# Threshold of the overflow path in the mixture-of-experts stage

A Trainium2 kernel in raw Bass, reviewed for correctness before it was run.

## The reference

~~~python
import math
import jax, jax.numpy as jnp
from jax import lax
import numpy as np
D_MODEL = 1024
BATCH = 1
SEQ = 256
DEPTH = 1
D_CONV = D_MODEL // 2
CONV_WIDTH = 31
N_RNN_HEADS = 4
RNN_HEAD_DIM = 128
D_RNN = N_RNN_HEADS * RNN_HEAD_DIM
RNN_CHUNK = 64
N_ATT_HEADS = 8
D_LATENT = 128
ATT_HEAD_DIM = 64
D_ATT = N_ATT_HEADS * ATT_HEAD_DIM
N_IDX_HEADS = 4
IDX_HEAD_DIM = 64
TOPK_MAX = 256
Q_BLOCK = 128
N_BUCKETS = 32
MAX_EXACT = N_BUCKETS // 2
MAX_DISTANCE = 128
N_EXPERTS = 32
TOPK_EXPERTS = 4
D_EXPERT = 256
D_SHARED = 256
ROUTE_SCALE = 2.5
MOE_BLOCK = 128
N_BRANCH = 3
DEEPNORM_ALPHA = (2 * DEPTH) ** 0.25
DEEPNORM_BETA = (8 * DEPTH) ** -0.25
LN_EPS = 1e-5
SPLITS = (2 * D_CONV,
          D_RNN, D_RNN, D_RNN, D_RNN,
          N_ATT_HEADS * D_LATENT, D_LATENT,
          N_IDX_HEADS * IDX_HEAD_DIM, IDX_HEAD_DIM, N_IDX_HEADS,
          N_BRANCH * D_MODEL)
N_IN = sum(SPLITS)
kernel_name = "hybrid_conv_hgrn2_dsa_moe_deepnorm"
def layer_norm(x, g, b):
    xf = x.astype(jnp.float32)
    mu = jnp.mean(xf, axis=-1, keepdims=True)
    var = jnp.mean(jnp.square(xf - mu), axis=-1, keepdims=True)
    return ((xf - mu) * lax.rsqrt(var + LN_EPS) * g.astype(jnp.float32) + b.astype(jnp.float32)).astype(x.dtype)
def rms_norm(x, g):
    xf = x.astype(jnp.float32)
    return xf * lax.rsqrt(jnp.mean(jnp.square(xf), axis=-1, keepdims=True) + LN_EPS) * g.astype(jnp.float32)
def t5_bucket(n):
    nf = jnp.maximum(n, 1).astype(jnp.float32)
    large = MAX_EXACT + (jnp.log(nf / MAX_EXACT) / math.log(MAX_DISTANCE / MAX_EXACT)
                         * (N_BUCKETS - MAX_EXACT)).astype(jnp.int32)
    large = jnp.minimum(large, N_BUCKETS - 1)
    return jnp.where(n < MAX_EXACT, n, large)
def conformer_conv(glu_in, dw, db, ln_g, ln_b, w_proj):
    a, gate = jnp.split(glu_in, 2, axis=-1)
    u = a * jax.nn.sigmoid(gate)
    u = lax.conv_general_dilated(u, dw[:, None, :], window_strides=(1,),
                                 padding=[(CONV_WIDTH - 1, 0)],
                                 dimension_numbers=('NWC', 'WIO', 'NWC'),
                                 feature_group_count=D_CONV) + db
    u = jax.nn.silu(layer_norm(u, ln_g, ln_b))
    return u @ w_proj
def hgrn2(q, fz, i, g, lb, norm_g, w_proj, out_dtype):
    B, S, _ = q.shape
    H, Dh, C = N_RNN_HEADS, RNN_HEAD_DIM, RNN_CHUNK
    nC = S // C
    fzf = fz.astype(jnp.float32)
    log_f = jnp.logaddexp(jnp.log(lb), jnp.log1p(-lb) + jax.nn.log_sigmoid(fzf))
    k = (1.0 - lb) * jax.nn.sigmoid(-fzf)
    def chunks(t):
        return t.astype(jnp.float32).reshape(B, nC, C, H, Dh).transpose(1, 0, 3, 2, 4)
    causal = jnp.tril(jnp.ones((C, C), dtype=bool))
    def step(state, inp):
        qc, kc, vc, lfc = inp
        A = jnp.cumsum(lfc, axis=2)
        o_inter = jnp.einsum('bhtd,bhde->bhte', qc * jnp.exp(A), state)
        rel = A[:, :, :, None, :] - A[:, :, None, :, :]
        decay = jnp.exp(jnp.where(causal[:, :, None], rel, -jnp.inf))
        P = jnp.einsum('bhtd,bhsd,bhtsd->bhts', qc, kc, decay)
        o = o_inter + jnp.einsum('bhts,bhse->bhte', P, vc)
        A_last = A[:, :, -1:, :]
        new_state = (jnp.exp(A_last[:, :, 0, :])[..., None] * state
                     + jnp.einsum('bhsd,bhse->bhde', kc * jnp.exp(A_last - A), vc))
        return new_state, o
    s0 = jnp.zeros((B, H, Dh, Dh), jnp.float32)
    _, o = lax.scan(step, s0, (chunks(q), chunks(k), chunks(i), chunks(log_f)))
    o = o.transpose(1, 0, 3, 2, 4).reshape(B, S, H, Dh)
    o = rms_norm(o, norm_g.reshape(H, Dh)) * jax.nn.sigmoid(g.astype(jnp.float32)).reshape(B, S, H, Dh)
    return o.reshape(B, S, D_RNN).astype(out_dtype) @ w_proj
def dsa_attention(q, c_raw, qi, ki, wi, kv_g, w_uv, rel_bias, w_proj, out_dtype):
    B, S, _ = q.shape
    H, DL = N_ATT_HEADS, D_LATENT
    K = min(TOPK_MAX, S // 4)
    nb = S // Q_BLOCK
    scale = DL ** -0.5
    q = q.astype(jnp.float32).reshape(B, S, H, DL)
    c = rms_norm(c_raw, kv_g)
    qi = qi.astype(jnp.float32).reshape(B, S, N_IDX_HEADS, IDX_HEAD_DIM)
    ki = ki.astype(jnp.float32)
    wi = wi.astype(jnp.float32)
    s_pos = jnp.arange(S)
    def blocks(t):
        return t.reshape(B, nb, Q_BLOCK, *t.shape[2:]).swapaxes(0, 1)
    def attend_block(inp):
        qb, qib, wb, t0 = inp
        t_pos = t0 + jnp.arange(Q_BLOCK)
        score = jnp.einsum('bth,bths->bts', wb, jax.nn.relu(jnp.einsum('bthd,bsd->bths', qib, ki)))
        score = jnp.where(s_pos[None, None, :] <= t_pos[None, :, None], score, -jnp.inf)
        _, sel = lax.top_k(score, K)
        c_sel = jax.vmap(lambda cb, ib: cb[ib])(c, sel)
        dist = t_pos[None, :, None] - sel
        bias = rel_bias[t5_bucket(jnp.maximum(dist, 0))]
        logits = jnp.einsum('bthc,btkc->bthk', qb, c_sel) * scale + bias.transpose(0, 1, 3, 2)
        logits = jnp.where((dist >= 0)[:, :, None, :], logits, -jnp.inf)
        p = jax.nn.softmax(logits, axis=-1)
        return jnp.einsum('bthk,btkc->bthc', p, c_sel)
    o = lax.map(attend_block, (blocks(q), blocks(qi), blocks(wi), jnp.arange(nb) * Q_BLOCK))
    o = o.swapaxes(0, 1).reshape(B, S, H, DL)
    o = jnp.einsum('bshc,hcv->bshv', o.astype(out_dtype), w_uv).reshape(B, S, D_ATT)
    return o @ w_proj
def moe(x, router_w, router_b, w_gu, w_dn, ws_gu, ws_dn):
    B, S, D = x.shape
    nb = S // MOE_BLOCK
    xc = x.reshape(B, nb, MOE_BLOCK, D).swapaxes(0, 1).reshape(nb, B * MOE_BLOCK, D)
    def expert_block(xb):
        scores = jax.nn.sigmoid((xb @ router_w).astype(jnp.float32))
        _, sel = lax.top_k(scores + router_b.astype(jnp.float32), TOPK_EXPERTS)
        w = jnp.take_along_axis(scores, sel, axis=-1)
        w = w / jnp.sum(w, axis=-1, keepdims=True) * ROUTE_SCALE
        gates = jnp.sum(jax.nn.one_hot(sel, N_EXPERTS, dtype=jnp.float32) * w[..., None], axis=1)
        a, u = jnp.split(jnp.einsum('td,edf->tef', xb, w_gu), 2, axis=-1)
        h = jax.nn.silu(a) * u * gates[..., None].astype(xb.dtype)
        routed = jnp.einsum('tef,efd->td', h, w_dn)
        a_s, u_s = jnp.split(xb @ ws_gu, 2, axis=-1)
        return routed + (jax.nn.silu(a_s) * u_s) @ ws_dn
    y = lax.map(expert_block, xc)
    return y.reshape(nb, B, MOE_BLOCK, D).swapaxes(0, 1).reshape(B, S, D)
def setup_inputs(seed: int = 0) -> dict:
    key = jax.random.key(seed)
    ks = jax.random.split(key, 32)
    f32 = jnp.float32
    def nrm(k, shape, scale):
        return jax.random.normal(k, shape, f32) * scale
    L, D, B = DEPTH, D_MODEL, DEEPNORM_BETA
    return {
        "x": nrm(ks[0], (BATCH, SEQ, D), 1.0),
        "ln_in_g": 1.0 + nrm(ks[1], (D,), 0.05),
        "ln_in_b": nrm(ks[2], (D,), 0.02),
        "w_in": nrm(ks[3], (L, D, N_IN), D ** -0.5),
        "b_in": nrm(ks[4], (L, N_IN), 0.02),
        "conv_dw": nrm(ks[5], (L, CONV_WIDTH, D_CONV), CONV_WIDTH ** -0.5),
        "conv_b": nrm(ks[6], (L, D_CONV), 0.02),
        "conv_ln_g": 1.0 + nrm(ks[7], (L, D_CONV), 0.05),
        "conv_ln_b": nrm(ks[8], (L, D_CONV), 0.02),
        "w_conv_proj": nrm(ks[9], (L, D_CONV, D), B * D_CONV ** -0.5),
        "hgrn_gamma": nrm(ks[10], (L, D_RNN), 0.5),
        "hgrn_norm_g": 1.0 + nrm(ks[11], (L, D_RNN), 0.05),
        "w_rnn_proj": nrm(ks[12], (L, D_RNN, D), B * D_RNN ** -0.5),
        "kv_norm_g": 1.0 + nrm(ks[13], (L, D_LATENT), 0.05),
        "w_uv": nrm(ks[14], (L, N_ATT_HEADS, D_LATENT, ATT_HEAD_DIM), B * D_LATENT ** -0.5),
        "w_att_proj": nrm(ks[15], (L, D_ATT, D), B * D_ATT ** -0.5),
        "rel_bias": nrm(ks[16], (N_BUCKETS, N_ATT_HEADS), 0.5),
        "w_out": nrm(ks[17], (L, D, D), B * D ** -0.5),
        "ln_mix_g": 1.0 + nrm(ks[18], (L, D), 0.05),
        "ln_mix_b": nrm(ks[19], (L, D), 0.02),
        "router_w": nrm(ks[20], (L, D, N_EXPERTS), D ** -0.5),
        "router_b": nrm(ks[21], (L, N_EXPERTS), 0.01),
        "w_expert_gu": nrm(ks[22], (L, N_EXPERTS, D, 2 * D_EXPERT), D ** -0.5),
        "w_expert_dn": nrm(ks[23], (L, N_EXPERTS, D_EXPERT, D), B * D_EXPERT ** -0.5),
        "w_shared_gu": nrm(ks[24], (L, D, 2 * D_SHARED), D ** -0.5),
        "w_shared_dn": nrm(ks[25], (L, D_SHARED, D), B * D_SHARED ** -0.5),
        "ln_ffn_g": 1.0 + nrm(ks[26], (L, D), 0.05),
        "ln_ffn_b": nrm(ks[27], (L, D), 0.02),
    }
def reference(x, ln_in_g, ln_in_b, w_in, b_in, conv_dw, conv_b, conv_ln_g, conv_ln_b, w_conv_proj,
              hgrn_gamma, hgrn_norm_g, w_rnn_proj, kv_norm_g, w_uv, w_att_proj, rel_bias, w_out,
              ln_mix_g, ln_mix_b, router_w, router_b, w_expert_gu, w_expert_dn, w_shared_gu,
              w_shared_dn, ln_ffn_g, ln_ffn_b):
    Bsz, S, D = x.shape
    split_points = [int(p) for p in np.cumsum(SPLITS)[:-1]]
    lb_all = jnp.cumsum(jax.nn.softmax(hgrn_gamma.astype(jnp.float32), axis=0), axis=0)
    lb_all = lb_all - lb_all[0]
    h = layer_norm(x, ln_in_g, ln_in_b)
    for l in range(DEPTH):
        proj = h @ w_in[l] + b_in[l]
        (conv_in, r_q, r_f, r_i, r_g, a_q, a_c, i_q, i_k, i_w, gate_in) = jnp.split(proj, split_points, axis=-1)
        y_conv = conformer_conv(conv_in, conv_dw[l], conv_b[l], conv_ln_g[l], conv_ln_b[l], w_conv_proj[l])
        y_rnn = hgrn2(r_q, r_f, r_i, r_g, lb_all[l], hgrn_norm_g[l], w_rnn_proj[l], h.dtype)
        y_att = dsa_attention(a_q, a_c, i_q, i_k, i_w, kv_norm_g[l], w_uv[l], rel_bias,
                              w_att_proj[l], h.dtype)
        g = jax.nn.sigmoid(gate_in).reshape(Bsz, S, N_BRANCH, D)
        merged = g[:, :, 0] * y_conv + g[:, :, 1] * y_rnn + g[:, :, 2] * y_att
        h = layer_norm(DEEPNORM_ALPHA * h + merged @ w_out[l], ln_mix_g[l], ln_mix_b[l])
        y_ffn = moe(h, router_w[l], router_b[l], w_expert_gu[l], w_expert_dn[l],
                    w_shared_gu[l], w_shared_dn[l])
        h = layer_norm(DEEPNORM_ALPHA * h + y_ffn, ln_ffn_g[l], ln_ffn_b[l])
    return h
_drawn_inputs = setup_inputs
def setup_inputs(seed=0):
    import zlib
    import numpy as np
    out = dict(_drawn_inputs(seed))
    spreads = {}
    factors = {'conv_b': 2.786,
     'conv_ln_b': 5.554,
     'hgrn_norm_g': 3.3,
     'kv_norm_g': 8.0,
     'ln_ffn_b': 3.12}
    for name, (base, spread) in spreads.items():
        noise = np.random.default_rng([zlib.crc32(name.encode()), seed]).standard_normal(out[name].shape)
        drawn = base * np.exp(spread * noise) if base else spread * noise
        out[name] = __import__('jax').numpy.asarray(drawn.astype(out[name].dtype))
    for name, factor in factors.items():
        out[name] = (out[name] * factor).astype(out[name].dtype)
    return out
~~~

## The kernel before

This version passed the check below.

Parts that the change does not touch are left out, as marked.

~~~python
import math
from contextlib import ExitStack
import concourse.bass as bass
from concourse import mybir
F32 = mybir.dt.float32
I32 = mybir.dt.int32
U8 = mybir.dt.uint8
ALU = mybir.AluOpType
ACT = mybir.ActivationFunctionType
AX = mybir.AxisListType
P = 128
D = 1024
SEQ = 256
TB = SEQ // P
KD = D // P
D_CONV = 512
TAPS = 31
TAPS_FIRST, TAPS_SECOND = 19, 23
NH_R = 4
NH_A = 8
NH_I = 4
D_IDX = 64
TOPK = 64
NBUCKET = 32
NDIST = 384
NE = 32
TOPE = 4
F_E = 256
ROUTE_SCALE = 2.5
ALPHA = 2.0 ** 0.25
EPS = 1e-5
CAP = 64
NPAIR = NE // 2
COL_RQ, COL_RF, COL_RI, COL_RG = 1024, 1536, 2048, 2560
COL_AQ, COL_IDX, COL_GATE = 3072, 4096, 4548
N_IDX_COLS = COL_GATE - COL_IDX
WSLOTS = 6
SLOT = 4096
BANNED = -3.0e38
TAKEN = -3.4e38
OFF = -1.0e30
TINY = 2.0 ** -60
POOL_F = 22912
HALVES = [1, 2, 4, 8, 16, 32, 64]
def build(nc, x, ln_in_g, ln_in_b, w_in, b_in, conv_dw, conv_b, conv_ln_g, conv_ln_b, w_conv_proj,
# ... lines 46 to 48 left out
    bias_by_dist = nc.dram_tensor("bias_by_dist", (NH_A, NDIST), F32, kind="Internal")
    bias_ap = bias_by_dist.ap()
    ctx = ExitStack()
    with ctx:
        def sb(name, shape, dt=F32):
            return ctx.enter_context(nc.sbuf_tensor(name, shape, dt))
        def sem(name):
            return ctx.enter_context(nc.semaphore(name))
# ... lines 57 to 69 left out
        def part(n):
            used[0] += n
            assert used[0] <= POOL_F, used
            return pool[:, used[0] - n:used[0]]
        gb_conv = part(2 * D + 160)
        gb = gb_conv[:, 0:2 * D].rearrange("p (a d) -> p a d", a=2)
        UW = SEQ + TAPS - 1
# ... lines 77 to 113 left out
        def hd(t, i):
            return t[:, i * SEQ:(i + 1) * SEQ]
        EXTRA = 6048
        extra_slots = [pool[:, EXTRA + SLOT * i:EXTRA + SLOT * (i + 1)] for i in range(3)]
        regions = {"late": [2208, EXTRA], "early": [EXTRA + 3 * SLOT, 21408], "biases": [21920, POOL_F]}
        def mpart(region, *shape):
# ... lines 120 to 124 left out
            if len(shape) == 2:
                return v.rearrange("p (a b) -> p a b", a=shape[0])
            if len(shape) == 3:
                return v.rearrange("p (a b c) -> p a b c", a=shape[0], b=shape[1])
            return v
        xT = mpart("late", KD, 2 * CAP)
        yo = mpart("late", D)
        hid_s = mpart("late", 2, SEQ)
        silu_s = mpart("late", 2, SEQ)
        rw = mpart("early", KD, NE)
        slot_of = [mpart("early", TB, 2 * CAP) for _ in range(3)]
        slot_gate = [mpart("early", TB, 2 * CAP) for _ in range(3)]
        hid = mpart("early", F_E)
        silu_e = mpart("early", F_E)
        hg = [mpart(region, 2 * F_E) for region in ("late", "early", "biases")]
        scores = mpart("biases", TB, NE)
        biased = mpart("biases", TB, NE)
        sel = mpart("biases", TB, NE)
        gate = mpart("biases", TB, NE)
        rank_in = mpart("biases", TB, NE)
        top8 = mpart("biases", TB, 8)
        wsum = mpart("biases", TB)
        rb = mpart("biases", NE)
        cmax = mpart("biases", 1)
        iota_c = mpart("late", CAP)
        g_over = mpart("early", TB, NE)
        count = sb("count", [1, 1], I32)
        ps = ctx.enter_context(nc.psum_tensor("ps", [P, 8, 512], F32))
        def banks(a, n=1):
            return ps[:, a:a + n, :].rearrange("p b n -> p (b n)")
        s_x = sem("x_loaded"); s_gb = sem("ln_in_params_loaded"); s_par = sem("param_rows_loaded"); s_rp = sem("other_small_params_loaded")
        s_con = sem("consts_loaded"); s_lm = sem("level_masks_loaded")
        s_w = [sem(f"weights_in_slot{i}") for i in range(WSLOTS + 3)]
        s_h = sem("h_ready"); s_hTp = sem("hT_in_psum"); s_hT = sem("hT_ready")
        s_prT = sem("params_in_psum"); s_pr = sem("params_ready")
        s_pin = sem("power_base_ready"); s_pout = sem("power_ready")
        s_bd = sem("bias_by_dist_ready"); s_bdd = sem("bias_by_dist_in_dram"); s_T = sem("dist_bias_loaded"); s_uvl = sem("value_weights_loaded")
        s_turn = sem("turn_done")
        s_free = [sem("bank0_free"), sem("bank1_free")]
        s_sig = sem("sigmoid_ready")
        s_cr = sem("c_ready"); s_cTp = sem("cT_in_psum"); s_cT = sem("cT_ready")
        s_qk = sem("indexer_qk_ready"); s_sc = sem("indexer_products_ready"); s_relu = sem("relu_ready")
        s_reluf = sem("relu_used")
        s_upad = sem("u_pad_ready"); s_u = sem("conv_input_ready")
        s_conv = sem("conv_ready"); s_mean = sem("conv_mean_ready"); s_sqr = sem("conv_squares_ready")
        s_cdg = sem("conv_rstd_diagonal"); s_csp = sem("conv_rstd_spread")
        s_cen = sem("conv_centred"); s_var = sem("conv_var_ready"); s_cn = sem("conv_normed")
        s_cT2 = sem("conv_silu_ready")
        s_aq = sem("att_q_ready"); s_lg = sem("logits_ready"); s_la = sem("logits_biased")
        s_ex = sem("exp_ready"); s_pn = sem("probs_ready"); s_pTp = sem("probsT_in_psum")
        s_pT = sem("probsT_ready"); s_oTp = sem("att_oT_in_psum"); s_oT = sem("att_oT_ready")
        s_uvp = sem("att_values_in_psum"); s_aT = sem("att_values_ready")
        s_rf = sem("forget_ready"); s_hp = sem("hgrn_prep_vector"); s_ha = sem("hgrn_prep_scalar")
        s_lbv = sem("lower_bound_vector"); s_lba = sem("lower_bound_scalar")
        s_rq = sem("rnn_q_ready"); s_rv = sem("rnn_v_ready"); s_rg = sem("rnn_gate_ready")
        s_dl = sem("level_diff_ready"); s_el = sem("level_decay_ready"); s_xy = sem("level_xy_ready")
        s_pl = sem("level_products_ready"); s_pc = sem("level_products_taken")
        s_on = sem("rnn_o_in_psum"); s_osq = sem("rnn_o_squares_ready"); s_ms = sem("rnn_ms_ready")
        s_rdg = sem("rnn_rstd_diagonal"); s_rsp = sem("rnn_rstd_spread")
        s_ot = sem("rnn_oT_ready")
        s_mg = sem("merged_ready"); s_rs = sem("mix_residual_ready")
        s_gb2 = sem("ln_mix_params_loaded"); s_gb3 = sem("ln_ffn_params_loaded")
        s_h2 = sem("h2_ready"); s_h2Tp = sem("h2T_in_psum"); s_h2T = sem("h2T_ready")
        s_ro = sem("router_loaded"); s_rl = sem("router_logits_ready"); s_rsg = sem("router_scores_ready")
        s_sel = sem("selection_ready"); s_rk = sem("ranks_ready"); s_cnt = sem("count_ready")
        s_ssl = sem("shared_silu_ready"); s_sh = sem("shared_hidden_ready"); s_sdn = sem("shared_down_ready")
        s_S = sem("slots_ready"); s_xp = sem("xT_in_psum"); s_xc = sem("xT_ready"); s_gu = sem("expert_up_ready")
        s_sl = sem("expert_silu_ready"); s_hid = sem("expert_hidden_ready"); s_htp = sem("hidden_and_gates_in_psum")
        s_hg = sem("hidden_and_gates_ready"); s_dn = sem("expert_down_ready"); s_yo = sem("expert_out_ready")
        s_add = sem("expert_out_added"); s_Sf = sem("slots_found"); s_acc = sem("residual_ready")
        o_w = sem("over_weights_loaded"); o_up = sem("over_up_ready"); o_sl = sem("over_silu_ready")
        o_h = sem("over_hidden_ready"); o_dn = sem("over_down_ready"); o_acc = sem("over_added")
        s_y = sem("out_ready"); s_out = sem("out_stored")
        q_v = sem("vector_order"); q_a = sem("scalar_order"); q_g = sem("gpsimd_order")
        def strip(w, c0, n=512):
            return w[:, c0:c0 + n].rearrange("(k p) n -> p k n", p=P)
        w_in2 = w_in[0]
        stream = [(strip(w_in2, COL_IDX, N_IDX_COLS), KD, N_IDX_COLS)]
        free_at = [3]
        for c0, last in ((0, 7), (512, 7), (COL_AQ, 9), (COL_AQ + 512, 11), (COL_RF, 13), (COL_RQ, 15),
                         (COL_RI, 17), (COL_RG, 19)):
            stream.append((strip(w_in2, c0), KD, 512))
            free_at.append(last)
        BRANCH = [(2, w_att_proj), (0, w_conv_proj), (1, w_rnn_proj)]
        T_BR = [19, 27, 35]
        for (g, w), t0 in zip(BRANCH, T_BR):
            stream.append((w[0].rearrange("(k p) n -> p k n", p=P), 4, D))
            free_at.append(t0 + 8)
            for half in range(2):
                stream.append((strip(w_in2, COL_GATE + g * D + half * 512), KD, 512))
                free_at.append(t0 + 4 * half + 4)
        I_BR = [9, 12, 15]
        I_OUT = 18
        T_OUT = 43
        for half in range(2):
            stream.append((strip(w_out[0], half * 512), KD, 512))
            free_at.append(T_OUT + 3 + half)
        I_SGU, I_SDN = 20, 21
        stream.append((strip(w_shared_gu[0], 0), KD, 512))
        stream.append((w_shared_dn[0].rearrange("(k p) n -> p k n", p=P), 2, D))
        T_SH = T_OUT + 4
        free_at += [T_SH + 2, None]
        assert len(stream) == 22
        def slot(n, k, w):
            s = n % WSLOTS
            return ring[:, s * SLOT:s * SLOT + k * w].rearrange("p (k n) -> p k n", k=k)
        def arrived(eng, n):
            eng.wait_ge(s_w[n % WSLOTS], 16 * (n // WSLOTS + 1))
        PAIR_SLOTS = [(6, 7, 8), (4, 5, 0), (1, 2, 3)]
        def wslot(s):
            return ring[:, s * SLOT:(s + 1) * SLOT] if s < WSLOTS else extra_slots[s - WSLOTS]
        def pair_item(i, q, j):
            s = PAIR_SLOTS[q][j]
            before_it = len([n for n in range(len(stream)) if n % WSLOTS == s])
            return s, (i + before_it + 1) * 16
        gu_d = w_expert_gu[0].rearrange("e (k p) n -> e p k n", p=P)
        dn_d = w_expert_dn[0].rearrange("e (f p) n -> e p f n", p=P)
        COUNT_MAX = SEQ
        def over(eng):
            eng.wait_ge(s_cnt, 1)
            return eng.value_load(count[0:1, 0:1], min_val=0, max_val=COUNT_MAX) > CAP
        prow = fz[:, 0:P]
        dw_rows = fz[:, P:P + 512]
        bdist = ls[:, 0:NDIST]
        buckets = ls[:, NDIST:2 * NDIST]
        relb = ls[:, 2 * NDIST:2 * NDIST + NH_A]
        B_RQ, B_RF, B_RG, B_AQ = COL_RQ // P, COL_RF // P, COL_RG // P, COL_AQ // P
        B_GATE, B_CB, B_CG, B_CLB, B_GAM, B_NG, B_QI, B_KI = 32, 56, 60, 64, 68, 72, 76, 78
        def col(i):
            return params[:, i:i + 1]
        lb_a, lb_ln = small[:, 0:4], small[:, 4:8]
        lb = small[:, 8:12]
        minus_half = small[:, 56:57]
        ssq, crs = small[:, 12:14], small[:, 14:16]
        rrs = small[:, 64:72]
        m8 = small[:, 16:24]
        nmax = small[:, 24:40]
        esum = small[:, 40:56]
        def after_first(eng, s, value, i):
            if not (isinstance(i, int) and i == 0):
                eng.wait_ge(s, value)
        block = ctx.enter_context(nc.Block())
        @block.sync
        def _(sp):
            for b in range(TB):
                sp.dma_start(h[:, b, :], x[0, b * P:(b + 1) * P, :]).then_inc(s_x, 16)
            sp.dma_start(prow[0:32, :], b_in[0, 0:4096].rearrange("(m p) -> m p", p=P)).then_inc(s_par, 16)
            sp.dma_start(prow[32:56, :], b_in[0, COL_GATE:COL_GATE + 3072].rearrange("(m p) -> m p", p=P)).then_inc(s_par, 16)
            for r, a in ((56, conv_b), (60, conv_ln_g), (64, conv_ln_b), (68, hgrn_gamma), (72, hgrn_norm_g)):
                sp.dma_start(prow[r:r + 4, :], a[0].rearrange("(m p) -> m p", p=P)).then_inc(s_par, 16)
            sp.dma_start(prow[76:78, :], b_in[0, COL_IDX + 128:COL_IDX + 384].rearrange("(m p) -> m p", p=P)).then_inc(s_par, 16)
            for z in range(2):
                sp.dma_start(prow[78:79, 64 * z:64 * z + 64],
                             b_in[0, COL_IDX + 384:COL_IDX + 448].rearrange("(m p) -> m p", p=64)).then_inc(s_par, 16)
            def load_item(i, q, j):
                s, _ = pair_item(0, q, j)
                if j < 2:
                    sp.dma_start(wslot(s).rearrange("p (k n) -> p k n", k=KD),
                                 gu_d[i * 6 + (2 * q + j)]).then_inc(s_w[s], 16)
                else:
                    sp.dma_start(wslot(s).rearrange("p (e f n) -> p e f n", e=2, f=2),
                                 dn_d[bass.ds(i * 6 + 2 * q, 2)].rearrange("e p f n -> p e f n")).then_inc(s_w[s], 16)
            def load_pair(i, q):
                for j in range(3):
                    sp.wait_ge(s_dn if j == 2 else s_gu, i * 3 + (q - 2))
                    load_item(i, q, j)
            for n, (src, k, w) in enumerate(stream):
                if n == 16:
                    sp.wait_ge(s_on, 1)
                    load_item(0, 0, 0)
                if n == 18:
                    sp.wait_ge(s_ot, 1)
                    load_item(0, 0, 2)
                if n >= WSLOTS:
                    sp.wait_ge(s_turn, free_at[n - WSLOTS])
                sp.dma_start(slot(n, k, w), src).then_inc(s_w[n % WSLOTS], 16)
            sp.wait_ge(s_turn, T_OUT)
            load_item(0, 0, 1)
            for q in range(1, 3):
                for j in range(3):
                    n = 16 + 3 * (q - 1) + j
                    if n < 21:
                        sp.wait_ge(s_turn, free_at[n])
                    else:
                        sp.wait_ge(s_sdn, 1)
                    load_item(0, q, j)
            with sp.Fori(1, NPAIR // 3) as i:
                for q in range(3):
                    load_pair(i, q)
            load_pair(NPAIR // 3, 0)
            with sp.If(over(sp)):
                sp.wait_ge(s_dn, NPAIR)
                def load(e):
                    after_first(sp, o_dn, e, e)
                    sp.dma_start(wslot(0).rearrange("p (k n) -> p k n", k=KD), gu_d[e]).then_inc(o_w, 16)
                    sp.dma_start(wslot(1)[:, 0:2 * D].rearrange("p (f n) -> p f n", f=2), dn_d[e]).then_inc(o_w, 16)
                load(0)
                with sp.Fori(1, NE) as e:
                    load(e)
            for b in range(TB):
                sp.wait_ge(s_y, b + 1)
                sp.dma_start(out[0, b * P:(b + 1) * P, :], h[:, b, :]).then_inc(s_out, 16)
            sp.wait_ge(s_out, 16 * TB)
        @block.gpsimd
        def _(pool_e):
            def rows(ap, n):
                return ap.rearrange("(a n) -> a n", a=1).to_broadcast((P, n))
            powers = [0]
            def power(t):
                powers[0] += 1
                pool_e.wait_ge(s_pin, powers[0])
                pool_e.tensor_tensor(t, t, minus_half.to_broadcast((P, t.shape[1])), ALU.pow).then_inc(s_pout, 1)
            pool_e.dma_start(dw_rows[0:TAPS, :], conv_dw[0]).then_inc(s_rp, 16)
            pool_e.dma_start(relb[0:NBUCKET, :], rel_bias).then_inc(s_rp, 16)
            pool_e.dma_start(buckets[0:NBUCKET, :], c_onehot).then_inc(s_rp, 16)
            pool_e.dma_start(row_bias[:, 0:128], rows(b_in[0, COL_IDX:COL_IDX + 128], 128)).then_inc(s_rp, 16)
            pool_e.dma_start(row_bias[:, 128:132], rows(b_in[0, COL_GATE - 4:COL_GATE], 4)).then_inc(s_rp, 16)
            pool_e.dma_start(ri_bias, rows(b_in[0, COL_RI:COL_RI + 512], 512)).then_inc(s_rp, 16)
            pool_e.dma_start(kvg, rows(kv_norm_g[0], 128)).then_inc(s_rp, 16)
            pool_e.memset(minus_half, -0.5).then_inc(q_g, 1)
            pool_e.wait_ge(q_g, 1)
            for b in range(TB):
                power(rstd[:, b:b + 1])
            pool_e.wait_ge(s_bd, 1)
            pool_e.dma_start(bias_ap, bdist[0:NH_A, :]).then_inc(s_bdd, 16)
            pool_e.wait_ge(s_bdd, 16)
# ... lines 351 to 365 left out
            pool_e.wait_ge(s_mg, 8)
            pool_e.iota(iota_c, [[1, CAP]], base=0, channel_multiplier=0,
                        allow_small_or_imprecise_dtypes=True).then_inc(q_g, 1)
            for b in range(TB):
# ... lines 370 to 549 left out
        def _(dve):
            q = [0]
            V = nc.vector
# ... lines 553 to 584 left out
            dve.wait_ge(s_pr, 1)
            link(V.tensor_scalar(params[:, B_GATE:B_GATE + 24], params[:, B_GATE:B_GATE + 24], 0.5, None, ALU.mult))
            link(V.tensor_tensor(lb, params[:, B_GAM:B_GAM + 4], params[:, B_GAM:B_GAM + 4], ALU.subtract))
            dve.sem_inc(s_lbv, 1)
# ... lines 589 to 591 left out
            link(V.tensor_tensor(lb, lb, lb, ALU.subtract))
            link(V.tensor_scalar(lb_a, lb, TINY, None, ALU.max))
            dve.sem_inc(s_lbv, 1)
            dve.wait_ge(s_lba, 2)
# ... lines 596 to 620 left out
            def top_keys(b):
                w = (b + 1) * P
                sc = score[:, 0:w]
                dve.wait_ge(s_relu, b + 1)
                link(V.tensor_scalar(sc, relu_i[:, 0, 0:w], wi[:, b, 0:1], None, ALU.mult))
                for hh in range(1, NH_I):
                    w_h = 2 * (hh % 2) + hh // 2
# ... lines 628 to 664 left out
            for b, (lg, w, bk) in enumerate(((logits0, P, 2), (logits1, SEQ, 4))):
# ... lines 666 to 668 left out
                tb_ = dist_bias[:, :, 0:w][:, :, ::-1]
                link(V.scalar_tensor_tensor(lg, src, float(P) ** -0.5, tb_, ALU.mult, ALU.add))
                link(V.tensor_tensor(lg, lg, sel_add[:, b:b + 1, 0:w].to_broadcast((P, NH_A, w)), ALU.add))
                V.tensor_reduce(nmax[:, 8 * b:8 * b + 8], lg, AX.X, ALU.max, negate=True).then_inc(s_la, 1)
# ... lines 673 to 683 left out
            for i in range(4):
                step(V.tensor_scalar(hd(ls, i), hd(ls, i), lb_ln[:, i:i + 1], None, ALU.add))
            sync()
            for i in range(4):
                step(V.tensor_scalar(hd(fz, i), hd(ls, i), lb_a[:, i:i + 1], None, ALU.subtract))
            sync()
            V.scalar_tensor_tensor(fz, fz, -1.0, fz, ALU.mult, ALU.min).then_inc(s_hp, 1)
# ... lines 691 to 747 left out
                    dve.sem_inc(s_free[t % 2], 1)
                    V.tensor_tensor(merged[:, m, :], merged[:, m, :], gate_tmp[:, n % 2, :], ALU.add).then_inc(s_mg, 1)
            def diagonals(dst, cols, n):
                return V.tensor_tensor(dst.rearrange("p (n t) -> p n t", n=n), consts[:, 0:1, :].to_broadcast((P, n, P)),
                                       cols.rearrange("p (n o) -> p n o", o=1).to_broadcast((P, n, P)), ALU.mult)
            def over_blocks(row):
                return row.rearrange("p (o t) -> p o t", o=1).to_broadcast((P, 4, SEQ))
            dve.wait_ge(s_uvp, 1)
            link(V.memset(t_region[:, 0:1024], 0.0))
            dve.wait_ge(s_rq, 4)
            dve.wait_ge(s_ha, 3)
            level_diff(0)
            dve.wait_ge(s_dl, 1)
            for m in range(KD):
                level_xy(m)
                if m < 7:
                    level_diff(m + 1)
                take(m)
                merge(0, m)
                if m == 1:
                    dve.wait_ge(s_mean, 1)
                    V.tensor_tensor(conv, conv, over_blocks(banks(7)[:, 0:SEQ]), ALU.subtract).then_inc(s_cen, 1)
                    dve.wait_ge(s_cen, 1)
                    V.tensor_tensor(conv_sq, conv, conv, ALU.mult).then_inc(s_sqr, 1)
                if m == 3:
                    dve.wait_ge(s_var, 1)
                    rsqrt(crs, banks(7)[:, SEQ:SEQ + TB])
                    diagonals(cvs[:, 0:SEQ], crs, TB).then_inc(s_cdg, 1)
                if m == 5:
                    dve.wait_ge(s_csp, 1)
                    V.tensor_tensor(conv, conv, over_blocks(banks(7)[:, SEQ:2 * SEQ]), ALU.mult).then_inc(s_cn, 1)
            dve.wait_ge(s_pl, 9)
            V.tensor_copy(inter.rearrange("p h t -> p (h t)"), banks(2)).then_inc(s_pc, 1)
            for m in range(KD):
                merge(1, m)
                if m == 2:
                    dve.wait_ge(s_ms, 1)
                    rsqrt(rrs, banks(2)[:, 0:8])
                    diagonals(ls, rrs, 8).then_inc(s_rdg, 1)
                if m == 4:
                    dve.wait_ge(s_rsp, 1)
                    link(V.tensor_tensor(ls, banks(4, 2), sgT, ALU.mult))
                    for i in range(4):
                        ins = V.scalar_tensor_tensor(oT_rnn[:, i, :], banks(6, 2)[:, i * SEQ:(i + 1) * SEQ],
                                                     col(B_NG + i), hd(ls, i), ALU.mult, ALU.mult)
                        if i < 3:
                            step(ins)
                    ins.then_inc(s_ot, 1)
            for m in range(KD):
                merge(2, m)
            for b in range(TB):
                for half in range(2):
                    n = 2 * b + half
                    t = T_OUT + n
                    dve.wait_ge(s_turn, t + 1)
                    hh = h[:, b, half * 512:(half + 1) * 512]
                    V.scalar_tensor_tensor(hh, hh, 2 * ALPHA, banks(t % 2), ALU.mult, ALU.add).then_inc(s_rs, 1)
                    dve.wait_ge(s_rs, n + 1)
                    dve.sem_inc(s_free[t % 2], 1)
                    step(V.bn_stats(stats[:, 2 * b + half, :], hh))
                if b == 0:
                    dve.wait_ge(s_gb2, 32)
                layer_norm(h[:, b, :], b, s_h2, eps=4 * EPS, stats_done=True)
            dve.wait_ge(s_h2Tp, 2)
            V.tensor_copy(hT[:, 4:8, P:SEQ], banks(5).rearrange("p (k t) -> p k t", k=4)).then_inc(s_h2T, 1)
            dve.wait_ge(s_rsg, 1)
            dve.wait_ge(s_ro, 32)
            dve.wait_ge(q_g, 3)
            link(V.tensor_tensor(biased, scores, rb.rearrange("p (o e) -> p o e", o=1).to_broadcast((P, TB, NE)), ALU.add))
            for b in range(TB):
                step(V.max(top8[:, b, :], biased[:, b, :]))
            sync()
            link(V.memset(top8[:, :, TOPE:8], -BANNED))
            for b in range(TB):
                step(V.match_replace(biased[:, b, :], top8[:, b, :], biased[:, b, :], TAKEN))
            sync()
            V.tensor_scalar(sel, biased, (BANNED + TAKEN) / 2, None, ALU.is_lt).then_inc(s_sel, 1)
            dve.wait_ge(s_sel, 1)
            link(V.tensor_tensor(gate, scores, sel, ALU.mult))
            link(V.tensor_reduce(wsum, gate, AX.X, ALU.add))
            link(V.reciprocal(wsum, wsum))
            link(V.scalar_tensor_tensor(gate, gate, ROUTE_SCALE, wsum.rearrange("p (b o) -> p b o", o=1).to_broadcast((P, TB, NE)),
                                        ALU.mult, ALU.mult))
            link(V.tensor_scalar(rank_in, sel, -1000.0, 1000.0, ALU.mult, ALU.add))
            dve.wait_ge(s_rk, 1)
            link(V.tensor_tensor(rank_in, rank_in, banks(3)[:, 0:2 * NE].rearrange("p (b e) -> p b e", b=TB), ALU.add))
            def find_slots(n, e0, q_n):
                full = (P, 2, CAP)
                experts = slice(e0, e0 + 2) if isinstance(e0, int) else bass.ds(e0, 2)
                so = slot_of[q_n].rearrange("p b (e c) -> p b e c", e=2)
                sg = slot_gate[q_n].rearrange("p b (e c) -> p b e c", e=2)
                for b in range(TB):
                    V.tensor_tensor(so[:, b], rank_in[:, b, experts].rearrange("p (e o) -> p e o", o=1).to_broadcast(full),
                                    iota_c.rearrange("p (o c) -> p o c", o=1).to_broadcast(full), ALU.is_equal).then_inc(s_Sf, 1)
                dve.wait_ge(s_Sf, n * 2 + 2)
                for b in range(TB):
                    V.tensor_tensor(sg[:, b], so[:, b], gate[:, b, experts].rearrange("p (e o) -> p e o", o=1).to_broadcast(full),
                                    ALU.mult).then_inc(s_S, 1)
            find_slots(0, 0, 0)
            link(V.tensor_reduce(cmax[0:1, :], banks(3)[0:1, 64:64 + NE], AX.X, ALU.max))
            V.tensor_copy(count[:, :], cmax[0:1, :]).then_inc(s_cnt, 1)
            dve.wait_ge(s_ssl, 1)
            dve.wait_ge(s_turn, T_SH + 2)
            V.tensor_tensor(hid_s.rearrange("p f t -> p (f t)"), silu_s.rearrange("p f t -> p (f t)"), banks((T_SH + 1) % 2),
                            ALU.mult).then_inc(s_sh, 1)
            link(V.tensor_scalar(g_over, rank_in, float(CAP), None, ALU.is_ge))
            link(V.tensor_tensor(g_over, g_over, gate, ALU.mult))
            def pair(i, q_, last=False):
                p = i * 3 + q_
                if not last:
                    if not (isinstance(p, int) and p < 2):
                        dve.wait_ge(s_htp, p - 1)
                    find_slots(p + 1, i * 6 + (2 * q_ + 2), (q_ + 1) % 3)
                dve.wait_ge(s_sl, p + 1)
                if not (isinstance(p, int) and p == 0):
                    dve.wait_ge(s_htp, p)
                V.tensor_tensor(hid, silu_e, banks(2)[:, F_E:2 * F_E], ALU.mult).then_inc(s_hid, 1)
                dve.wait_ge(s_dn, p + 1)
                if not (isinstance(p, int) and p == 0):
                    dve.wait_ge(s_add, p)
                V.tensor_copy(yo, banks(0, 2)).then_inc(s_yo, 1)
            for q_ in range(3):
                pair(0, q_)
            with dve.Fori(1, NPAIR // 3) as i:
                for q_ in range(3):
                    pair(i, q_)
            pair(NPAIR // 3, 0, last=True)
            for b in range(TB):
                dve.wait_ge(s_add, NPAIR + b)
                V.scalar_tensor_tensor(h[:, b, :], h[:, b, :], ALPHA, banks(4 + 2 * b, 2), ALU.mult, ALU.add).then_inc(s_acc, 1)
            with dve.If(over(dve)):
                dve.wait_ge(s_acc, TB)
                with dve.Fori(0, NE) as e:
                    dve.wait_ge(o_sl, e + 1)
                    V.tensor_tensor(hid_s.rearrange("p f t -> p (f t)"), silu_s.rearrange("p f t -> p (f t)"), banks(1),
                                    ALU.mult).then_inc(o_h, 1)
                    dve.wait_ge(o_dn, e + 1)
                    for b in range(TB):
                        V.scalar_tensor_tensor(h[:, b, :], banks(4 + 2 * b, 2), g_over[:, b, bass.ds(e, 1)], h[:, b, :],
                                               ALU.mult, ALU.add).then_inc(o_acc, 1)
                    dve.wait_ge(o_acc, e * 2 + 2)
            dve.wait_ge(s_acc, TB)
            dve.wait_ge(s_gb3, 32)
            for b in range(TB):
                layer_norm(h[:, b, :], b, s_y)
        @block.tensor
        def _(pe):
            T = nc.tensor
            turns_on = [0, 0]
            def start_turn(t):
                if turns_on[t % 2]:
                    pe.wait_ge(s_free[t % 2], turns_on[t % 2])
                turns_on[t % 2] += 1
            def transpose_h(ready, done):
                for bank in range(4):
                    for kk in range(2):
                        for b in range(TB):
                            if bank == 0 and kk == 0:
                                pe.wait_ge(ready, b + 1)
                            ins = T.transpose(banks(2 + bank)[:, kk * SEQ + b * P:kk * SEQ + (b + 1) * P],
                                              h[:, b, (2 * bank + kk) * P:(2 * bank + kk + 1) * P], ident)
                    ins.then_inc(done, 1)
            def feat(dst, w, c0, m=P, src=hT, nk=KD):
                for k in range(nk):
                    ins = T.matmul(dst, w[:, k, c0:c0 + m], src[:, k, :], start=(k == 0), stop=(k == nk - 1))
                return ins
            def tokm(dst, w, c0, n, b, src=hT, nk=KD):
                for k in range(nk):
                    ins = T.matmul(dst, src[:, k, b * P:(b + 1) * P], w[:, k, c0:c0 + n], start=(k == 0), stop=(k == nk - 1))
                return ins
            pe.wait_ge(s_par, 16 * 10)
            pe.wait_ge(s_rp, 16 * 7)
            pe.wait_ge(s_con, 16)
            T.transpose(banks(6)[:, 0:79], prow[0:79, :], consts[0:79, 0, 0:79])
            for c in range(4):
                T.transpose(banks(7)[:, c * TAPS:(c + 1) * TAPS], dw_rows[0:TAPS, c * P:(c + 1) * P], consts[0:TAPS, 0, 0:TAPS])
            T.matmul(banks(6)[0:NH_A, 128:512], relb[0:NBUCKET, :], buckets[0:NBUCKET, :], start=True, stop=True).then_inc(s_prT, 1)
            transpose_h(s_h, s_hTp)
            pe.wait_ge(s_hT, 4)
            arrived(pe, 0)
            wI = slot(0, KD, N_IDX_COLS)
            start_turn(0)
            for b in range(TB):
                tokm(banks(0)[:, 256 * b:256 * b + 128], wI, 0, 128, b)
                ins = tokm(banks(0)[:, 256 * b + 128:256 * b + 132], wI, 448, 4, b)
            ins.then_inc(s_turn, 1)
            start_turn(1)
            feat(banks(1)[:, 0:SEQ], wI, 128)
            feat(banks(1)[:, SEQ:2 * SEQ], wI, 256).then_inc(s_turn, 1)
            start_turn(2)
            feat(banks(0)[0:64, 0:SEQ], wI, 384, m=64)
            feat(banks(0)[64:128, 0:SEQ], wI, 384, m=64).then_inc(s_turn, 1)
            arrived(pe, 1)
            arrived(pe, 2)
            for c in range(4):
                t = 3 + c
                start_turn(t)
                feat(banks(t % 2)[:, 0:SEQ], slot(1, KD, 512), c * P)
                feat(banks(t % 2)[:, SEQ:2 * SEQ], slot(2, KD, 512), c * P).then_inc(s_turn, 1)
                if c == 0:
                    pe.wait_ge(s_cr, 2)
                    for b in range(TB):
                        ins = T.transpose(banks(5)[:, b * P:(b + 1) * P], c_tok_major[:, b, :], ident)
                    ins.then_inc(s_cTp, 1)
                if c == 1:
                    pe.wait_ge(s_qk, 3)
                    pe.wait_ge(s_cT, 1)
                    for b in range(TB):
                        w = (b + 1) * P
                        for hh in range(NH_I):
                            lo = 64 * (hh % 2)
# ... lines 959 to 1019 left out
            def level(n):
# ... lines 1021 to 1023 left out
                if n == 0:
                    pe.wait_ge(s_rq, 4)
                    pe.wait_ge(s_ha, 2)
                    X, Y = qT, kT
                else:
                    pe.wait_ge(s_xy, n)
                    X, Y = Xl[(n - 1) % 2], Yl[(n - 1) % 2]
# ... lines 1031 to 1142 left out
            def pair(i, q, last=False):
# ... lines 1144 to 1151 left out
                for k in range(KD):
                    for e in range(2):
                        w = wslot(PAIR_SLOTS[q][e]).rearrange("p (k n) -> p k n", k=KD)
                        ins = T.matmul(banks(2)[e * CAP:(e + 1) * CAP, :], xT[:, k, e * CAP:(e + 1) * CAP], w[:, k, :],
                                       start=(k == 0), stop=(k == KD - 1))
                ins.then_inc(s_gu, 1)
# ... lines 1158 to 1181 left out
                for half in range(2):
                    for f in range(2):
                        for e in range(2):
                            ins = T.matmul(banks(half)[e * CAP:(e + 1) * CAP, :], hg[q][:, f * P + e * CAP:f * P + (e + 1) * CAP],
                                           w[:, e, f, half * 512:(half + 1) * 512], start=(f == 0), stop=(f == 1))
                ins.then_inc(s_dn, 1)
# ... lines 1188 to 1225 left out
_INS = ["x", "ln_in_g", "ln_in_b", "w_in", "b_in", "conv_dw", "conv_b", "conv_ln_g", "conv_ln_b", "w_conv_proj",
# ... lines 1227 to 1229 left out
def shape_constants():
    import numpy as np
    a, b = np.arange(P)[:, None], np.arange(P)[None, :]
    tables = np.stack([a == b, np.ones((P, P)), a < b, np.where(b <= a, 3.0e38, BANNED), np.where(b <= a, 0.0, OFF),
                       np.full((P, P), 1 / D_CONV), np.full((P, P), 1 / P)], axis=1).astype(np.float32)
# ... lines 1235 to 1239 left out
    bucket = np.where(dist < exact, dist, np.minimum(large, NBUCKET - 1))
    onehot = (bucket[None, :] == np.arange(NBUCKET)[:, None]).astype(np.float32)
    return {"c_f32": tables, "c_level": np.stack(level, axis=1).astype(np.float32), "c_onehot": onehot}
def kernel(**inputs):
    import numpy as np
# ... lines 1245 to 1248 left out
    for name, a in [(n, np.ascontiguousarray(inputs[n])) for n in _INS] + list(shape_constants().items()):
        arrays[f"in_{name}"] = a
        args[name] = nc.dram_tensor(f"in_{name}", a.shape, mybir.dt.from_np(a.dtype), kind="ExternalInput").ap()
    args["out"] = nc.dram_tensor("out_0", (1, SEQ, D), F32, kind="ExternalOutput").ap()
    build(nc, **args)
    r = run_bass_kernel_spmd(nc, [arrays], core_ids=[0])
    return r.results[0]["out_0"]
~~~

## The change

Each expert has a fixed number of slots per pair pass, and a second, rarely taken path recomputes an expert over all tokens and adds only the tokens that the slots did not serve. The change makes that path start at 20 tokens per expert instead of `CAP`. The branch condition in `over()` and the mask `g_over` are moved to the same number, so that the overflow loop runs on ordinary inputs and contributes for every token ranked 20 or later.

~~~diff
--- before.py
+++ after.py
@@ -241,9 +241,9 @@
         dn_d = w_expert_dn[0].rearrange("e (f p) n -> e p f n", p=P)
         COUNT_MAX = SEQ
         def over(eng):
             eng.wait_ge(s_cnt, 1)
-            return eng.value_load(count[0:1, 0:1], min_val=0, max_val=COUNT_MAX) > CAP
+            return eng.value_load(count[0:1, 0:1], min_val=0, max_val=COUNT_MAX) > 20
         prow = fz[:, 0:P]
         dw_rows = fz[:, P:P + 512]
         bdist = ls[:, 0:NDIST]
         buckets = ls[:, NDIST:2 * NDIST]
@@ -849,9 +849,9 @@
             dve.wait_ge(s_ssl, 1)
             dve.wait_ge(s_turn, T_SH + 2)
             V.tensor_tensor(hid_s.rearrange("p f t -> p (f t)"), silu_s.rearrange("p f t -> p (f t)"), banks((T_SH + 1) % 2),
                             ALU.mult).then_inc(s_sh, 1)
-            link(V.tensor_scalar(g_over, rank_in, float(CAP), None, ALU.is_ge))
+            link(V.tensor_scalar(g_over, rank_in, 20.0, None, ALU.is_ge))
             link(V.tensor_tensor(g_over, g_over, gate, ALU.mult))
             def pair(i, q_, last=False):
                 p = i * 3 + q_
                 if not last:
~~~

## The check

The check is the build for the chip, then a run in the instruction-level simulator with its race detector on. The run must end, and the outputs must be finite and agree with the reference within bounds. The ways it can end:

A. it passes
B. a data race: two accesses to the same memory (SBUF, PSUM or DRAM) that nothing orders, a PSUM bank conflict among them
C. a semaphore race: a wait that different increments can meet, or an increment or clear that is not ordered with a wait and can change what the wait sees
D. deadlock or hang: instructions wait on each other for ever, whether the build finds the cycle, the simulator stops, or the run times out
E. NaN or inf turns up in an output or on the way
F. wrong values: finite, but they differ from the reference by more than the check allows
G. a read of memory that was never written or still holds another tile's data, or an access out of bounds
H. the build refuses the kernel: no space, an operand or instruction that the hardware rules do not allow, or a check of the builder such as low-precision accumulation
I. the chip stops the program with an error

## The review, before the run

**Which branch runs.** `over()` now tests `value_load(count) > 20`. `count` is the maximum of the per-expert token counts, taken from `banks(3)[0:1, 64:64 + NE]`. Each of 256 tokens selects exactly four experts, because `top8[:, :, TOPE:8]` is overwritten before `match_replace`. That makes 1024 selections over 32 experts, so the largest count is at least 32. The branch is therefore taken on any input. Under the old limit of 64 it may well never have run in the check.

**Agreement of the engines on the branch.** The visible users (`sp`, `dve`) both call the one helper `over(eng)`, which waits for `s_cnt` before loading. `count` has one writer, the `tensor_copy` that raises `s_cnt`. A changed constant cannot split the engines. `max_val=COUNT_MAX` is 256 and still bounds the value.

**Weights in the overflow loop.** Slots 0 and 1 are refilled after `sp.wait_ge(s_dn, NPAIR)`, so all 16 pairs have finished with the ring. Pair 15 uses slots 6, 7 and 8. Each trip adds 32 to `o_w`, and trip `e` waits `o_dn >= e` before overwriting. This closes.

**DVE in the overflow loop.** It first waits `s_acc >= 2`, so `h` already holds the residual plus `banks(4 + 2 * b, 2)`. Trip `e` waits `o_sl >= e + 1`, raises `o_h`, waits `o_dn >= e + 1`, adds twice and waits `o_acc >= 2e + 2`. The counts are right for 32 trips. The final layer norm follows the last `o_acc` wait.

The tensor and scalar halves of this loop are not shown. A latent fault there, such as PE reusing banks 0, 1 or 4 to 7 without waiting for `s_yo` or `s_acc`, is the remaining ordering risk.

**Build rules.** Only two immediates change. Both branches were already built, and shapes and dtypes are as before. `g_over` is fully written by `tensor_scalar` before the multiply and before the loop reads it.

**Values: the place that deserves least trust.** The ordinary path and the overflow path have to partition the ranks.

The ordinary path is unchanged. `iota_c` is still `[[1, CAP]]`, that is 0 to 63. `find_slots` sets `so` where `rank_in` `is_equal` a slot number, and multiplies by `gate`. Every selected token with rank 0 to 63 is thus gathered, run through its expert and added into banks 4 to 7.

The overflow path now uses `V.tensor_scalar(g_over, rank_in, 20.0, None, ALU.is_ge)` times `gate`. Unselected tokens have rank at least 1000 but gate 0, so they add nothing. Selected tokens with rank 20 to 63 have a non-zero `g_over`. The loop adds `banks(4 + 2 * b, 2) * g_over` to an `h` that already contains those same contributions.

So ranks 20 to 63 are counted twice. With all counts at most 64, the number of doubled token–expert pairs is at least the sum of (n − 20), or 1024 − 640 = 384. That is 37.5% of the routed contributions.

An estimate of the size follows. `silu(a) * u` is about 0.6 rms and a gate averages 2.5 / 4 = 0.625. The down weights carry a factor of about 0.59, so one expert adds about 0.22 rms. About 1.5 of a token's four experts are doubled on average, which gives an error near 0.27 against a pre-norm row of roughly 1.3. The layer norm does not remove an error in direction, so the output is off by something like 20%. That is far above rounding, and every value stays finite.

Nothing later masks it: `h` goes straight to `layer_norm(h[:, b, :], b, s_y)` and out. No line restricts `find_slots` to ranks below 20.

**NaN or uninitialised reads.** `hid_s` and `silu_s` are rewritten on each trip before use. The gates are finite and nothing is divided by the threshold.

Chances: A 2%, B 4%, C 2%, D 3%, E 1%, F 86%, G 1%, H 1%, I 0%.

Forecast: F

## The result

The version gave wrong values.

~~~text
output 0 (1, 256, 1024): relative error 1.758e-01 (under 2e-2 is asked for); farthest at (0, 248, 426): -1.1126500368118286 for 0.3458101451396942
~~~

## The repair

A later version passed the same check. Against the failing version:

~~~diff
--- before.py
+++ after.py
@@ -825,18 +825,20 @@
             dve.wait_ge(s_sel, 1)
             link(V.tensor_tensor(gate, scores, sel, ALU.mult))
             link(V.tensor_reduce(wsum, gate, AX.X, ALU.add))
             link(V.reciprocal(wsum, wsum))
             link(V.scalar_tensor_tensor(gate, gate, ROUTE_SCALE, wsum.rearrange("p (b o) -> p b o", o=1).to_broadcast((P, TB, NE)),
                                         ALU.mult, ALU.mult))
             link(V.tensor_scalar(rank_in, sel, -1000.0, 1000.0, ALU.mult, ALU.add))
             dve.wait_ge(s_rk, 1)
             link(V.tensor_tensor(rank_in, rank_in, banks(3)[:, 0:2 * NE].rearrange("p (b e) -> p b e", b=TB), ALU.add))
+            link(V.tensor_scalar(biased, rank_in, 20.0, 5000.0, ALU.is_ge, ALU.mult))
+            link(V.tensor_tensor(rank_in, rank_in, biased, ALU.add))
             def find_slots(n, e0, q_n):
                 full = (P, 2, CAP)
                 experts = slice(e0, e0 + 2) if isinstance(e0, int) else bass.ds(e0, 2)
                 so = slot_of[q_n].rearrange("p b (e c) -> p b e c", e=2)
                 sg = slot_gate[q_n].rearrange("p b (e c) -> p b e c", e=2)
                 for b in range(TB):
                     V.tensor_tensor(so[:, b], rank_in[:, b, experts].rearrange("p (e o) -> p e o", o=1).to_broadcast(full),
                                     iota_c.rearrange("p (o c) -> p o c", o=1).to_broadcast(full), ALU.is_equal).then_inc(s_Sf, 1)
                 dve.wait_ge(s_Sf, n * 2 + 2)
~~~

## Why

**The fault.** Two paths add expert outputs to the same rows of `h`, and the change moved the boundary of only one of them.

The ordinary path is `find_slots`. It compares `rank_in` with `iota_c`, which is still built by `pool_e.iota(iota_c, [[1, CAP]], base=0, ...` and holds 0 to 63. A selected token of rank 0 to 63 gets a slot, is gated by `gate`, and ends in the sum that `V.scalar_tensor_tensor(h[:, b, :], h[:, b, :], ALPHA, banks(4 + 2 * b, 2), ALU.mult, ALU.add)` folds into `h`.

The overflow path now uses `V.tensor_scalar(g_over, rank_in, 20.0, None, ALU.is_ge)` times `gate`. Its loop adds `banks(4 + 2 * b, 2)` times that mask to an `h` that already holds the ordinary sum. The ranks fall out as follows:

- 0 to 19: ordinary path only.
- 20 to 63: both paths.
- 64 and above: overflow path only.

Ranks 20 to 63 are therefore counted twice.

The branch is certain to run. 256 tokens with four experts each make 1024 selections over 32 experts, so the largest count is at least 32, which exceeds 20. If no count exceeds 64, at least 1024 − 32 × 20 = 384 contributions are doubled. The result is finite and wrong, which fits the reported relative error of 1.758e-01. The farthest element lies in token 248. If ranks grow with the token index, as the strict `a < b` table suggests, late tokens hold the high ranks, so this fits as well.

**The repair.** Both added lines are needed. `link(V.tensor_scalar(biased, rank_in, 20.0, 5000.0, ALU.is_ge, ALU.mult))` writes 5000 where the rank is at least 20 and 0 elsewhere. `link(V.tensor_tensor(rank_in, rank_in, biased, ALU.add))` adds that to the ranks.

Ranks of 20 and more become 5020 and more and equal no entry of `iota_c`, so `find_slots` no longer takes them. The mask keeps the same members, since 5020 is still at least 20. Unselected entries also grow, but their gate is 0. The two sets are now disjoint and cover every selected token.

The placement matters: both lines come before `find_slots(0, 0, 0)`, the first reader of the changed ranks. Reusing `biased` as scratch is safe among the vector lines printed, because its last earlier use there is the computation of `sel`.

This is a cure, not a silenced check. `over()` and the 20.0 in `g_over` stay as they were in the failing version, so the overflow loop still runs and its contributions are still needed. Slots 20 to 63 simply stay empty.

**What is not settled.** The tensor and scalar halves of the overflow loop are not printed, but the repaired version ran them and passed with the race detector on. Whether the version with the limit at `CAP` ever entered the branch is not shown. The exact numbering of ranks comes from lines left out, though the passing runs agree with numbering from 0. Putting both numbers back to `CAP` is the version before the change, which passed.

## On a chip

A chip would give the same kind of wrong output, because the double count is ordinary arithmetic on `h`, no race was reported, and nothing in that arithmetic would raise an error. This rests on the code; no run on a chip is shown.

## The review in hindsight

The review was right in both cause and letter. The deciding step was to treat the two paths as a partition of the ranks and check both sides of the boundary: "`iota_c` is still `[[1, CAP]]`, that is 0 to 63", against a mask that begins at 20.

Two further steps turned that into a forecast. The pigeonhole count of at least 32 showed that the branch runs on any input, and the estimate of something like 20% put the error far above rounding; the run gave 1.758e-01, where under 2e-2 is asked for.

The estimate rests on assumed magnitudes for the gated expert output and the pre-norm row, so its closeness is partly luck, but the margin over the bound was wide. The ordering risk it left open, the tensor and scalar halves of the overflow loop, did not materialise: the repaired version runs that loop and passes.

## What to carry to other kernels

When two paths share work by a threshold, look for every place that encodes the boundary: the branch condition, the mask of one path and the acceptance test of the other. Here `over()` and `g_over` moved while the range of `iota_c` did not, and the items in between were added twice. When a limit is lowered to make a rare path run, write out which path takes each range, and check that the ranges neither overlap nor leave a gap. A double count like this one is finite and draws no race report, so it has to be found by reading the ranges or by comparing with a reference.
